# A change to a kernel

A Trainium2 kernel in raw Bass. Each change is traced through the code before it is run; then its result is given, and at the end why.

## The inputs

From the reference program:

~~~python
D_MODEL = 1024
BATCH = 1
SEQ = 256
DEPTH = 2
HEAD_DIM = 64
N_HEADS_A = 4
N_HEADS_B = 4
N_HEADS_C = 4
N_HEADS_D = 4
N_KV_D = 2
DIFF_DIM = HEAD_DIM // 2
IDX_HEADS = 8
IDX_DIM = 64
TOPK_MAX = 256
WINDOW = 128
BLOCK = 128
D_FF = 4 * D_MODEL
D_PLE = 256
ROPE_THETA = 10000.0
EPS = 1e-6
NEG_INF = -1e30
MIX_WIDTH = (N_HEADS_A + N_HEADS_B + N_HEADS_C + N_HEADS_D) * HEAD_DIM
SPLIT_WIDTHS = (
    N_HEADS_A * HEAD_DIM, N_HEADS_A * HEAD_DIM, N_HEADS_A * HEAD_DIM,
    IDX_HEADS * IDX_DIM, IDX_DIM, IDX_HEADS,
    N_HEADS_B * HEAD_DIM, N_HEADS_B * HEAD_DIM, N_HEADS_B * HEAD_DIM,
    N_HEADS_B,
    N_HEADS_C * HEAD_DIM, N_HEADS_C * HEAD_DIM, N_HEADS_C * HEAD_DIM,
    N_HEADS_D * HEAD_DIM, N_KV_D * HEAD_DIM, N_KV_D * HEAD_DIM,
)
D_IN = sum(SPLIT_WIDTHS)
ATTN_GROUPS = ((128, 1), (512, 4), (2048, 16))
N_GROUPS = len(ATTN_GROUPS)
HEADS_PER_GROUP = 6
N_ATTN_HEADS = N_GROUPS * HEADS_PER_GROUP
ATTN_WIDTH = N_ATTN_HEADS * HEAD_DIM
def setup_inputs(seed=0):
    out = dict(first_inputs(seed))
    for name, value in second_inputs(seed + 1).items():
        if name != "x":
            out[name + "_2"] = value
    return out
def setup_inputs(seed=0):
    import zlib
    import numpy as np
    out = dict(_drawn_inputs(seed))
    spreads = {}
    factors = {'lambda_q2': 5.467,
     'diff_subln': 2.851,
     'norm_pre_mlp': 2.765,
     'norm_post_mlp': 2.983,
     'rel_bias_2': 8.0,
     'b_in_2': 8.0,
     'sinks': 4.735}
    for name, (base, spread) in spreads.items():
        noise = np.random.default_rng([zlib.crc32(name.encode()), seed]).standard_normal(out[name].shape)
        drawn = base * np.exp(spread * noise) if base else spread * noise
        out[name] = __import__('jax').numpy.asarray(drawn.astype(out[name].dtype))
    for name, factor in factors.items():
        out[name] = (out[name] * factor).astype(out[name].dtype)
    return out
~~~

## The kernel

This version passes the check below. Parts that the changes do not touch are left out, as marked.

~~~python
import math
from contextlib import ExitStack
import numpy as np
import concourse.bass as bass
from concourse import mybir
F32 = mybir.dt.float32
F32R = mybir.dt.float32r
BF16 = mybir.dt.bfloat16
I32 = mybir.dt.int32
ALU = mybir.AluOpType
ACT = mybir.ActivationFunctionType
AX = mybir.AxisListType
P = 128
DM = 1024
S = 256
# ... lines 16 to 18 left out
COLS = 512
# ... lines 20 to 22 left out
PARTS = 2
HD = 64
# ... lines 25 to 41 left out
ATTN_W = 1152
# ... lines 43 to 48 left out
RH, RDV = 4, 512
# ... lines 50 to 53 left out
V_RET, V_GATE, V_AP, V_RP, V_OUT, V_FFN, UNITS2 = 14, 30, 46, 48, 56, 60, 104
T_QK, T_JOB, T_MIX, T_N2, T_P, T_MLP, T_PX, TS1 = 4, 11, 30, 34, 38, 40, 56, 60
T2_QK, T2_JOB, T2_YA, T2_RET, T2_YB, T2_M, T2_FX, T2_FFN, TS2 = 4, 13, 31, 34, 42, 50, 54, 58, 80
# ... lines 57 to 70 left out
def split_no(blk, t):
    if blk == 0:
        return t if t <= T_QK else t - (T_MIX - T_QK)
    if t <= T2_QK:
        return t
    return t - (T2_YA - T2_QK) - (0 if t <= T2_RET else T2_YB - T2_RET)
class Tally:
    def __init__(self, sem, per, credit=0, step=1):
        self.sem, self.per, self.credit, self.step = sem, per, credit, step
    def at(self, blk, layer, k):
        base = self.credit + (DEPTH * self.per[0] if blk else 0)
        return layer * (self.per[blk] * self.step) + (k + base) * self.step
def constants():
# ... lines 84 to 94 left out
    gam = np.log(1.0 - 2.0 ** (-5.0 - np.arange(RH)))
# ... lines 96 to 117 left out
def program(nc, a, out):
    bias_rows = nc.dram_tensor("bias_rows", (18, P, 512), F32, kind="Internal").ap()
    with ExitStack() as ctx:
# ... lines 121 to 138 left out
        def room(lo, *dims):
            n = int(np.prod(dims))
            ap = arena[:, lo:lo + n]
# ... lines 142 to 152 left out
        RT, RTP = (gains[:].rearrange("p a b -> p (a b)")[:, lo:hi] for lo, hi in ((0, 1152), (1152, 1664)))
        CO = gains[:].rearrange("p a b -> p (a b)")[:, 512:1024].rearrange("p (m h d) -> p m h d", m=TILES, d=HD)
        CB = gains[:].rearrange("p a b -> p (a b)")[:, 1664:1920]
# ... lines 156 to 162 left out
        ZQK = room(0, TILES, 2 * ATTN_W)
        ZV = room(4608, TILES, ATTN_W)
        QT2 = room(6912, 18, S)
# ... lines 166 to 169 left out
        QK = room(0, TILES, 2048)
        VR = room(4096, TILES, 2048)
        QTR = room(8192, 16, S)
        SCT = room(12288, RH, 384)
# ... lines 174 to 187 left out
        decay = sb("decay", [P, RH, 2, P])
# ... lines 189 to 215 left out
        s_raw = [Tally(sem(f"s_raw{n}"), (UNITS1 // RAW, UNITS2 // RAW + more), step=16)
                 for n, more in enumerate((1, 1, FJ - 1, FJ - 1))]
# ... lines 218 to 221 left out
        s_evac = Tally(sem("s_evac"), (CH1, 29), credit=2)
        s_t = Tally(sem("s_t"), (TS1, TS2))
        s_thi = Tally(sem("s_thi"), (TS1 - 26, TS2 - 35))
        s_tfree = Tally(sem("s_tfree"), (TS1, TS2), credit=2)
# ... lines 226 to 258 left out
        s_sc = Tally(sem("s_sc"), (0, RH))
        s_sd2 = Tally(sem("s_sd2"), (0, RH))
        s_ro = Tally(sem("s_ro"), (0, RH))
        s_yr = Tally(sem("s_yr"), (0, RH))
# ... lines 263 to 285 left out
        def _(sp):
# ... lines 287 to 290 left out
            def rows(w, L, r0, kb, c0, cols):
                return w[bass.ds(L, 1), r0:r0 + kb * P, :][:, :, bass.ds(c0, cols)].rearrange(
# ... lines 293 to 295 left out
            with nc.allow_non_contiguous_dma(reason="small parameters"):
# ... lines 297 to 300 left out
                for n, name in enumerate(("norm_pre_mix", "norm_pre_mlp")):
                    const(pre[:, n], a[name].rearrange("l (k p) -> p l k", p=P), s_xin)
                for n, name in enumerate(("lambda_q1", "lambda_k1", "lambda_q2", "lambda_k2")):
                    const(lamv[:, n * 64:n * 64 + 64], a[name].rearrange("l n -> (l n)").partition_broadcast(P))
                const(lamc, a["c_lam"].partition_broadcast(P))
            with sp.Fori(0, DEPTH) as L:
                w = a["w_in"]
                with sp.Fori(0, 3) as i:
# ... lines 309 to 319 left out
                for n, name in enumerate(("norm_post_mix", "norm_post_mlp")):
                    sp.dma_start(gains[:, n:n + 1, :], a[name][bass.ds(L, 1), :].partition_broadcast(P)).then_inc(
                        s_gain.sem, 16)
                sp.dma_start(PB[:], a["p"][bass.ds(L, 1)].rearrange("l b (m p) d -> p (l b m) d", p=P)).then_inc(
# ... lines 324 to 327 left out
                with sp.Fori(0, 7) as i:
# ... lines 329 to 331 left out
                    for n in range(2):
                        src = down[bass.ds(L, 1)][:, bass.ds(i * COLS, COLS), n * COLS:(n + 1) * COLS].rearrange(
# ... lines 334 to 343 left out
            with sp.Fori(0, DEPTH) as L:
                w = a["w_in_2"]
                def bias_in(c, c0, cols, slot):
                    sp.wait_ge(s_evac.sem, s_evac.at(1, L, c - 1))
                    src = a["b_in_2"][bass.ds(L, 1), :][:, bass.ds(c0, cols)].partition_broadcast(P)
# ... lines 349 to 356 left out
                with sp.Fori(0, 3) as i:
# ... lines 358 to 361 left out
                w_in_chunks(0, V_RET, 7, RQ0, 1)
                with sp.Fori(0, 3) as i:
                    w_in_chunks(i, V_RET + 2, 8, RQ0 + COLS)
                w_in_chunks(0, V_RET + 14, 14, RQ0 + 7 * COLS, 1)
                with sp.Fori(0, 4) as i:
                    w_in_chunks(i, V_GATE, 15, RQ0 + 8 * COLS)
                sp.wait_ge(s_rot.sem, s_rot.at(1, L, 4))
                for n, name in enumerate(("ln1_g_2", "ln1_b_2")):
                    sp.dma_start(gains[:, n:n + 1, :], a[name][bass.ds(L, 1), :].partition_broadcast(P)).then_inc(
# ... lines 371 to 380 left out
                def gate_up(j, u, k, slot):
                    sp.wait_ge(s_lo.sem, s_lo.at(1, L, u - RAW + 1))
                    dst = raw[:, slot].rearrange("p (k g n) -> p k g n", k=UK, g=2)
                    for g, wt in enumerate((gate, up)):
                        src = wt[bass.ds(L, 1), 512 * k:512 * k + 512, :][:, :, bass.ds(j * 256, 256)].rearrange(
# ... lines 386 to 389 left out
                with sp.Fori(0, FJ - 1) as i:
                    for k in range(2):
                        gate_up(i + 1, 4 * i + V_FFN + 2 + k, k, (V_FFN + 2 + k) % RAW)
                    for n in range(2):
                        src = down[bass.ds(L, 1)][:, bass.ds(i * 256, 256), n * COLS:(n + 1) * COLS].rearrange(
# ... lines 395 to 400 left out
                for n, name in enumerate(("ln2_g_2", "ln2_b_2")):
                    sp.dma_start(gains[:, n:n + 1, :], a[name][bass.ds(L, 1), :].partition_broadcast(P)).then_inc(
# ... lines 403 to 450 left out
        def _(pe):
            def unit(blk, L, i, c, hx, lx, k0, kb, cols, dst, first, last, halves=False):
                hi = whi[:, c % PARTS, 0:kb * cols].rearrange("p (k n) -> p k n", n=cols)
                lo = wlo[:, c % PARTS, 0:kb * cols].rearrange("p (k n) -> p k n", n=cols)
                pe.wait_ge(s_hi.sem, s_hi.at(blk, L, 4 * i + c + 1))
                for k in range(kb):
                    for m in range(TILES):
                        rows = slice(m * P, (m + 1) * P)
                        nc.tensor.matmul(dst(m), hx[:, k0 + k, rows], hi[:, k, :], start=first and k == 0, stop=False)
                        nc.tensor.matmul(dst(m), lx[:, k0 + k, rows], hi[:, k, :], start=False, stop=False)
# ... lines 461 to 463 left out
                for k, m in order:
                    mm = nc.tensor.matmul(dst(m), hx[:, k0 + k, m * P:(m + 1) * P], lo[:, k, :],
# ... lines 466 to 474 left out
            def transposes(blk, L, i, t, blocks):
                pe.wait_ge(s_tfree.sem, s_tfree.at(blk, L, 2 * i + t - 1))
                for n, src in enumerate(blocks):
                    tr = nc.tensor.transpose(T[:, t % 2, n * P:(n + 1) * P], src, ident[:])
                tr.then_inc(s_t.sem, 1)
            def both(src, blocks):
                return [src[:, m, b * P:(b + 1) * P] for b in blocks for m in range(TILES)]
            def first_chunk(blk, L, c, t, xh, x, group=0):
                for k, (ready, n) in enumerate(((s_xh, xh), (s_x, x))):
                    pe.wait_ge(ready.sem, ready.at(blk, L, n))
                    turn(blk, L, 0, t + 2 * k, X[:, :, k * COLS:(k + 1) * COLS], UK)
                for k in range(2):
                    pe.wait_ge(s_tfree.sem, s_tfree.at(blk, L, t + 2 + 2 * k))
                    unit(blk, L, 0, c + k, XH, XL, UK * k, UK, COLS, bank_pair(group), k == 0, k == 1)
            def second_chunk(blk, L, c, between, group=0):
                unit(blk, L, 0, c, XH, XL, 0, UK, COLS, bank_pair(group), True, False)
                between()
                unit(blk, L, 0, c + 1, XH, XL, UK, UK, COLS, bank_pair(group), False, True)
            def turn(blk, L, i, t, src, nblocks, per=2):
                for b in range(0, nblocks, per):
                    transposes(blk, L, i, t + b // per, both(src, range(b, min(b + per, nblocks))))
            def job_outputs(blk, L, q, jobs, t0):
                kind, m, x = jobs[q]
                pe.wait_ge(s_tfree.sem, s_tfree.at(blk, L, t0 + job_end(jobs, q)))
                if jobs is JOBS1 and q == 0:
                    pe.wait_ge(s_evac.sem, s_evac.at(0, L, CH1))
# ... lines 501 to 536 left out
            def logits1(L, q):
# ... lines 538 to 542 left out
                if kind in "CD":
                    q0 = Q_TURN_C if kind == "C" else Q_TURN_D
                    pe.wait_ge(s_tfree.sem, s_tfree.at(0, L, T_JOB + job_banks(JOBS1, q0)))
# ... lines 546 to 573 left out
            def logits2(L, q):
# ... lines 575 to 577 left out
                for g in range(3):
                    for h in range(2):
                        part = slice(HD * h, HD * (h + 1))
                        b = 3 * g + j
                        mm = nc.tensor.matmul(logit_set(q, h)[:, g, :], QT2[part, b, m * P:(m + 1) * P],
                                              QT2[part, 9 + b, 0:n], start=True, stop=True)
# ... lines 584 to 596 left out
            with pe.Fori(0, DEPTH) as L:
                first_chunk(0, L, 0, 0, 0, 0)
                for c in range(1, 4):
                    pe.wait_ge(s_evac.sem, s_evac.at(0, L, c - 1))
# ... lines 601 to 619 left out
                pe.wait_ge(s_evac.sem, s_evac.at(0, L, 3))
                w_in_unit(4, 0)
                pe.wait_ge(s_tfree.sem, s_tfree.at(0, L, T_QK + 3))
# ... lines 623 to 628 left out
                pe.wait_ge(s_evac.sem, s_evac.at(0, L, 4))
# ... lines 630 to 634 left out
                pe.wait_ge(s_tfree.sem, s_tfree.at(0, L, T_JOB))
                pe.wait_ge(s_evac.sem, s_evac.at(0, L, 5))
                pe.wait_ge(s_rl.sem, s_rl.at(0, L, 3))
                def beside(q, logits_made):
                    if not logits_made:
                        if q == Q_TURN_D + 1:
                            pe.wait_ge(s_rope.sem, s_rope.at(0, L, 2))
                            pe.wait_ge(s_prope.sem, s_prope.at(0, L, 3))
                            pe.wait_ge(s_tfree.sem, s_tfree.at(0, L, T_JOB + job_end(JOBS1, Q_TURN_D - 1)))
                            turn_qk(T_JOB - T_QK + job_banks(JOBS1, Q_TURN_D) - 2, zb(D_Q), zb(D_Q + P), db(P), db(2 * P))
                    elif q == 0:
                        w_in_unit(6, 0, LAST1)
                        pe.wait_ge(s_evac.sem, s_evac.at(0, L, 6))
                    elif q == Q_TURN_C + 1:
                        pe.wait_ge(s_prope.sem, s_prope.at(0, L, 2))
                        pe.wait_ge(s_tfree.sem, s_tfree.at(0, L, T_JOB + job_end(JOBS1, Q_TURN_C - 1)))
                        turn_qk(T_JOB - T_QK + job_banks(JOBS1, Q_TURN_C) - 2, zb(C_Q), zb(C_Q + P), zb(C_K), zb(C_K + P))
                        w_in_unit(6, 1, LAST1)
                        pe.wait_ge(s_tfree.sem, s_tfree.at(0, L, T_JOB + job_banks(JOBS1, Q_TURN_C)))
                    elif q == Q_TURN_D + 1:
                        pe.wait_ge(s_tfree.sem, s_tfree.at(0, L, T_JOB + job_banks(JOBS1, Q_TURN_D)))
                run_jobs(0, L, JOBS1, T_JOB, logits1, PR, beside)
                pe.wait_ge(s_o.sem, s_o.at(0, L, len(JOBS1)))
                turn(0, L, 0, T_MIX, Z[:, :, MIX0:MIX0 + DM], UK)
                pe.wait_ge(s_tfree.sem, s_tfree.at(0, L, T_MIX + 2))
                unit(0, L, 0, U_OUT, XH, XL, 0, UK, COLS, bank_pair(1), True, False)
                pe.wait_ge(s_mix.sem, s_mix.at(0, L, 1))
                turn(0, L, 0, T_MIX + 2, Z[:, :, MIX0 + UK * P:MIX0 + DM], UK)
                unit(0, L, 0, U_OUT + 1, XH, XL, 0, UK, COLS, bank_pair(0), True, False)
                pe.wait_ge(s_tfree.sem, s_tfree.at(0, L, T_N2))
                for n in range(2):
                    unit(0, L, 0, U_OUT + 2 + n, XH, XL, UK, UK, COLS, bank_pair(1 - n), False, True, n == 1)
                def inner_turn(i, j):
                    pe.wait_ge(s_h.sem, s_h.at(0, L, i + j + 1))
                    turn(0, L, i, T_MLP + 2 * j, H, UK)
                def down(i, c, first, last, t):
                    pe.wait_ge(s_tfree.sem, s_tfree.at(0, L, 2 * i + t))
                    for n in range(2):
                        unit(0, L, i, c + n, MH, ML, 0, UK, COLS, bank_pair(1 + n), first, last, last and n == 1)
                first_chunk(0, L, U_MLP, T_N2, 1, 1, 2)
                pe.wait_ge(s_p.sem, s_p.at(0, L, 1))
                turn(0, L, 0, T_P, PB, 2, per=1)
                second_chunk(0, L, U_MLP + 2, lambda: inner_turn(0, 0))
                down(0, U_MLP + 4, True, False, T_MLP + 2)
                inner_turn(0, 1)
                with pe.Fori(0, 6) as i:
                    chunk(0, L, i, U_MLP + 6, 0)
                    down(i, U_MLP + 8, False, False, T_MLP + 4)
                    inner_turn(i, 2)
                unit(0, L, 0, U_PLE0, YH, YL, 0, 2, COLS, bank_pair(0), True, True)
                down(0, U_DN7, False, True, T_MLP + 16)
                pe.wait_ge(s_sq.sem, s_sq.at(0, L, 6))
                pe.wait_ge(s_ng.sem, s_ng.at(0, L, 6))
                unit(0, L, 0, U_PLE1, YH, YL, 0, 2, COLS, bank_pair(1), True, True)
                pe.wait_ge(s_pp.sem, s_pp.at(0, L, 1))
                first_chunk(0, L, U_PLE1 + 1, T_PX, 2, 2)
                pe.wait_ge(s_pp.sem, s_pp.at(0, L, 2))
                chunk(0, L, 0, U_PLE1 + 3, 1)
            with pe.Fori(0, DEPTH) as L:
# ... lines 694 to 706 stand in the diff
                    turn(1, L, 0, T2_YA, YA, 3, per=1)
                def ret_unit(u):
                    if u == 0:
                        pe.wait_ge(s_tfree.sem, s_tfree.at(1, L, T2_JOB))
                    elif u % 2 == 0:
                        pe.wait_ge(s_evac.sem, s_evac.at(1, L, SEG1 + u // 2))
                    unit(1, L, 0, V_RET + u, XH, XL, UK * (u % 2), UK, COLS, bank_pair(2), u % 2 == 0, u % 2 == 1)
                ret_unit(0)
                pe.wait_ge(s_evac.sem, s_evac.at(1, L, SEG1))
                for q in range(len(JOBS2) + 2):
                    if q >= 2:
                        job_outputs(1, L, q - 2, JOBS2, T2_JOB)
                    if q < len(JOBS2):
                        logits2(L, q)
                    if 1 <= q <= len(JOBS2):
                        for kt in range(JOBS2[q - 1][1] + 1):
                            pair_turn(L, q - 1, kt)
                    if q + 1 < ATT_UNITS:
                        ret_unit(q + 1)
                def scores(h):
                    for kt in range(TILES):
                        for b in range(2):
                            o = A[:, h % 2, 0:S] if kt == 0 else A[:, h % 2, S:S + P]
                            mm = nc.tensor.matmul(o, QTR[:, 8 + 2 * h + b, kt * P:(kt + 1) * P],
                                                  QTR[:, 2 * h + b, kt * P:S], start=b == 0, stop=b == 1)
                    mm.then_inc(s_sc.sem, 1)
                def outputs(h):
                    v = lambda kt: VR[:, kt, h * RDV:(h + 1) * RDV]
                    nc.tensor.matmul(A[:, 0], SCT[:, h, 0:P], v(0), start=True, stop=True)
# ... lines 736 to 750 stand in the diff
                w_in_chunk(0, 14, V_RET + 14)
                for h in range(RH):
                    c = 15 + h
                    pe.wait_ge(s_evac.sem, s_evac.at(1, L, c - 1))
                    unit(1, L, 0, V_GATE + 2 * h, XH, XL, 0, UK, COLS, bank_pair(c % 2), True, False)
                    if h:
                        pe.wait_ge(s_yr.sem, s_yr.at(1, L, h))
                    else:
                        pe.wait_ge(s_sd2.sem, s_sd2.at(1, L, RH))
                        pe.wait_ge(s_evac.sem, s_evac.at(1, L, 15))
                    outputs(h)
                    unit(1, L, 0, V_GATE + 2 * h + 1, XH, XL, UK, UK, COLS, bank_pair(c % 2), False, True)
                w_in_chunk(0, 19, V_GATE + 8)
                w_in_chunk(0, 20, V_GATE + 10)
                pe.wait_ge(s_yb.sem, s_yb.at(1, L, 4))
                turn(1, L, 0, T2_YB, QK[:, :, DM:], KB)
                w_in_chunk(0, 21, V_GATE + 12)
                w_in_chunk(0, 22, V_GATE + 14)
                for n in range(2):
                    turn(1, L, 0, T2_YB + 4 + 2 * n, QK[:, :, n * COLS:(n + 1) * COLS], UK)
                    pe.wait_ge(s_evac.sem, s_evac.at(1, L, 22 + n))
                    unit(1, L, 0, V_AP + n, MH, ML, 0, 3, COLS, bank_pair(1 - n), True, True)
                pe.wait_ge(s_tfree.sem, s_tfree.at(1, L, T2_M))
                for n in range(2):
                    pe.wait_ge(s_evac.sem, s_evac.at(1, L, 24 + n))
                    for k in range(4):
                        if n == 1 and k == 2:
                            pe.wait_ge(s_m.sem, s_m.at(1, L, 1))
                            turn(1, L, 0, T2_M, M, UK)
                        hx, lx = (XH, XL) if k < 2 else (YH, YL)
                        unit(1, L, 0, V_RP + 4 * n + k, hx, lx, UK * (k % 2), UK, COLS, bank_pair(1 - n), k == 0, k == 3)
                pe.wait_ge(s_tfree.sem, s_tfree.at(1, L, T2_M + 2))
                unit(1, L, 0, V_OUT, XH, XL, 0, UK, COLS, bank_pair(1), True, False)
                pe.wait_ge(s_m.sem, s_m.at(1, L, 2))
                turn(1, L, 0, T2_M + 2, M[:, :, COLS:DM], UK)
                unit(1, L, 0, V_OUT + 1, XH, XL, 0, UK, COLS, bank_pair(0), True, False)
                pe.wait_ge(s_tfree.sem, s_tfree.at(1, L, T2_FX))
                for n in range(2):
                    unit(1, L, 0, V_OUT + 2 + n, XH, XL, UK, UK, COLS, bank_pair(1 - n), False, True, n == 1)
                def inner_turn2(i, j):
                    pe.wait_ge(s_h.sem, s_h.at(1, L, i + j + 1))
                    turn(1, L, i, T2_FFN + 2 * j, H2, 2, per=1)
                def down2(i, c, first, last, t):
                    pe.wait_ge(s_tfree.sem, s_tfree.at(1, L, 2 * i + t))
                    for n in range(2):
                        unit(1, L, i, c + n, MH, ML, 0, 2, COLS, bank_pair(1 + n), first, last, last and n == 1)
                first_chunk(1, L, V_FFN, T2_FX, 1, 1, 2)
                second_chunk(1, L, V_FFN + 2, lambda: inner_turn2(0, 0))
                down2(0, V_FFN + 4, True, False, T2_FFN + 2)
                inner_turn2(0, 1)
                with pe.Fori(0, FJ - 2) as i:
# ... lines 802 to 806 left out
        def _(act):
            def act_(out_, in_, func, **kw):
                return nc.scalar.activation(out_, in_, func, **kw)
            def hi(blk, L, i, c):
                n, slot = size(blk, c), c % RAW
                act.wait_ge(s_raw[slot].sem, landed(blk, L, i, c))
                act.wait_ge(s_used.sem, s_used.at(blk, L, 4 * i + c - 1))
                act_(whi[:, c % PARTS, 0:n], raw[:, slot, 0:n], ACT.Copy).then_inc(s_hi.sem, 1)
            def his(blk, L, i, *cs):
                for c in cs:
                    hi(blk, L, i, c)
# ... lines 818 to 829 left out
            def turn_copy(blk, L, t, n, dst):
                for b in range(0, n, 2):
                    tt = t + b // 2
                    act.wait_ge(s_t.sem, s_t.at(blk, L, tt + 1))
                    k = min(2, n - b)
                    act_(dst[:, b:b + k, :], T[:, tt % 2, 0:k * S].rearrange("p (k s) -> p k s", s=S),
                         ACT.Copy).then_inc(s_tfree.sem, 1)
# ... lines 837 to 856 left out
            def pair_copies(L, q):
                m = JOBS2[q][1]
                for kt in range(m + 1):
                    for h in range(2):
                        t = T2_JOB + job_banks(JOBS2, q) + 2 * kt + h
                        act.wait_ge(s_t.sem, s_t.at(1, L, t + 1))
                        act_(PT2[m][:, h, kt], T[:, t % 2, 0:384], ACT.Copy).then_inc(s_tfree.sem, 1)
# ... lines 864 to 881 left out
            with act.Fori(0, DEPTH) as L:
                act.wait_ge(s_cur.sem, s_cur.at(0, L, 1))
                turn_hi(0, L, 0, 0, UK, XH, gain=prec[:, 0])
                hi(0, L, 0, 0)
                turn_hi(0, L, 0, 2, UK, XH[:, UK:KB], gain=prec[:, 0, UK:KB])
                hi(0, L, 0, 1)
# ... lines 888 to 892 left out
                def project(i, c, cols=COLS):
                    act.wait_ge(s_used.sem, s_used.at(0, L, 4 * i + 2 * c + 2))
                    for m in range(TILES):
                        dst = Z[:, m, c * COLS:c * COLS + cols] if isinstance(i, int) else \
                            Z[:, m, bass.ds(i * 1024 + c * COLS, cols)]
                        src = pair(2 if c == CH1 - 1 else c % 2)[:, m, 0:cols]
                        ins = act_(dst, src, ACT.Copy, scale=stat[:, 2, 0, m:m + 1])
                    ins.then_inc(s_evac.sem, 1)
                act.wait_ge(s_rs.sem, s_rs.at(0, L, 1))
                for c in range(3):
                    his(0, L, 0, 2 * c + 2, 2 * c + 3)
                    project(0, c)
# ... lines 905 to 910 left out
                hi(0, L, 0, 8)
                turn_copy(0, L, T_QK, 5, QT)
                hi(0, L, 0, 9)
                project(0, 3)
                hi(0, L, 0, 10)
                relus(1, 0, range(IDX_HEADS))
                hi(0, L, 0, 11)
                project(0, 4)
# ... lines 919 to 921 left out
                turn_copy(0, L, T_QK + 3, 4, QT[:, 5:9])
                hi(0, L, 0, 12)
# ... lines 924 to 926 left out
                turn_copy(0, L, T_QK + 5, 4, QT[:, 9:13])
                hi(0, L, 0, 13)
                project(0, 5)
                for q in range(len(JOBS1)):
                    exps(0, L, q, JOBS1, PR)
                    if q == Q_TURN_C + 1:
                        turn_copy(0, L, T_JOB + job_banks(JOBS1, Q_TURN_C) - 2, 4, QT[:, 13:17])
                        project(0, 6, LAST1)
                    elif q == Q_TURN_D:
                        turn_copy(0, L, T_JOB + job_banks(JOBS1, Q_TURN_D) - 2, 4, QT[:, 17:21])
                    elif q in (3, 4):
                        hi(0, L, 0, 11 + q)
                turn_hi(0, L, 0, T_MIX, UK, XH)
                root(0, L, 2, 1, 8)
                hi(0, L, 0, U_OUT + 2)
# ... lines 942 to 950 left out
                his(0, L, 0, U_OUT + 3, U_OUT + 4)
                squares(2, 0, 1, U_OUT + 3)
                squares(2, 1, 0, U_OUT + 4)
                root(0, L, 3, 2, 2)
                turn_hi(0, L, 0, T_N2, KB, XH, gain=prec[:, 1])
                hi(0, L, 0, U_OUT + 5)
                act.wait_ge(s_x.sem, s_x.at(0, L, 1))
                for m in range(TILES):
                    ins = act_(room(12288, TILES, DM)[:, m], X[:, m, :], ACT.Square, accum_out=stat[:, 0, 3, m:m + 1])
                ins.then_inc(s_ss.sem, 1)
                root(0, L, 4, 3, 2)
                act.wait_ge(s_rs.sem, s_rs.at(0, L, 2))
                def inner(i, j, used, bank=0):
                    act.wait_ge(s_used.sem, s_used.at(0, L, 4 * i + used))
                    for m in range(TILES):
                        ins = act_(H[:, m, :], pair(bank)[:, m, :], ACT.Relu, scale=stat[:, 2, 3, m:m + 1])
                    ins.then_inc(s_act.sem, 1)
                hi(0, L, 0, U_MLP + 2)
                inner(0, 0, U_MLP + 2, 2)
                turn_hi(0, L, 0, T_P, 2, YH, per=1)
                hi(0, L, 0, U_MLP + 3)
                turn_hi(0, L, 0, T_MLP, UK, MH)
                with act.Fori(0, 6) as i:
                    his(0, L, i, U_MLP + 4, U_MLP + 5)
                    inner(i, 1, U_MLP + 4)
                    his(0, L, i, U_MLP + 6, U_MLP + 7)
                    turn_hi(0, L, i, T_MLP + 2, UK, MH)
                his(0, L, 0, U_MLP + 28, U_MLP + 29)
                inner(0, 7, U_MLP + 28)
                hi(0, L, 0, U_PLE0)
                turn_hi(0, L, 0, T_MLP + 14, UK, MH)
                his(0, L, 0, U_DN7, U_DN7 + 1, U_PLE1)
                squares(4, 0, 1, U_DN7 + 1)
                squares(4, 1, 2, U_DN7 + 2)
                hi(0, L, 0, U_PLE1 + 1)
                root(0, L, 5, 4, 2)
                for n, unit in enumerate((U_PLE0, U_PLE1)):
                    act.wait_ge(s_used.sem, s_used.at(0, L, unit + 1))
                    act_(PP[:, :, n * COLS:(n + 1) * COLS], pair(n), ACT.Copy).then_inc(s_pp.sem, 1)
                turn_hi(0, L, 0, T_PX, KB, XH)
                his(0, L, 0, U_PLE1 + 2, U_PLE1 + 3, U_PLE1 + 4)
                for n in range(2):
                    act.wait_ge(s_used.sem, s_used.at(0, L, U_PLE1 + 3 + 2 * n))
                    act.wait_ge(s_sgf.sem, s_sgf.at(0, L, n))
                    for m in range(TILES):
                        act_(SG[:, m], pair(n)[:, m], ACT.Sigmoid).then_inc(s_sg.sem, 1)
# ... lines 997 to 1006 stand in the diff
                    if 1 <= q <= len(JOBS2):
                        pair_copies(L, q - 1)
                    hi(1, L, 0, V_RET + 2 + q)
                    if q < len(JOBS2):
# ... lines 1011 to 1018 stand in the diff
                for h in range(RH):
                    hi(1, L, 0, V_GATE + 2 * h + 2)
                    root(1, L, h + 1, h % 2, 2)
                    hi(1, L, 0, V_GATE + 2 * h + 3)
                    gate(15 + h, ACT.Silu, SZ, GZ)
                for c in range(19, 23):
                    hi(1, L, 0, 2 * c + 2)
                    if c == 20:
                        turn_hi(1, L, 0, T2_YB, KB, YH)
                    if c == 22:
                        turn_hi(1, L, 0, T2_YB + 4, 4, XH)
                    hi(1, L, 0, 2 * c + 3)
                    gt = VR[:, :, (c - 19) * COLS:(c - 18) * COLS]
                    gate(c, ACT.Sigmoid, gt, gt)
                hi(1, L, 0, V_RP)
                turn_hi(1, L, 0, T2_YB + 6, 4, XH[:, 4:8])
                his(1, L, 0, *range(V_RP + 1, V_RP + 8))
                turn_hi(1, L, 0, T2_M, 4, XH)
                his(1, L, 0, V_OUT, V_OUT + 1, V_OUT + 2)
                turn_hi(1, L, 0, T2_M + 2, 4, XH[:, 4:8])
                his(1, L, 0, V_OUT + 3, V_FFN)
                root(1, L, 5, 2, 2)
                turn_hi(1, L, 0, T2_FX, KB, XH)
                hi(1, L, 0, V_FFN + 1)
                def inner2(i, j, used, bank=0):
                    act.wait_ge(s_used.sem, s_used.at(1, L, 4 * i + used))
                    act_(H2, pair(bank)[:, :, 0:256], ACT.Silu).then_inc(s_act.sem, 1)
                hi(1, L, 0, V_FFN + 2)
                inner2(0, 0, V_FFN + 2, 2)
                hi(1, L, 0, V_FFN + 3)
                turn_hi(1, L, 0, T2_FFN, 2, MH, per=1)
                with act.Fori(0, FJ - 2) as i:
                    his(1, L, i, V_FFN + 4, V_FFN + 5)
                    inner2(i, 1, V_FFN + 4)
                    his(1, L, i, V_FFN + 6, V_FFN + 7)
                    turn_hi(1, L, i, T2_FFN + 2, 2, MH, per=1)
                e = 4 * (FJ - 2)
                his(1, L, 0, V_FFN + 4 + e, V_FFN + 5 + e)
                inner2(0, FJ - 1, V_FFN + 4 + e)
                his(1, L, 0, V_FFN + 6 + e, V_FFN + 7 + e)
                turn_hi(1, L, 0, T2_FFN + 2 * (FJ - 1), 2, MH, per=1)
                root(1, L, 6, 3, 2)
        @block.gpsimd
        def _(pool):
            tt, ts = nc.gpsimd.tensor_tensor, nc.gpsimd.tensor_scalar
# ... lines 1064 to 1096 left out
            with pool.Fori(0, DEPTH) as L:
                pool.wait_ge(s_pp.sem, s_pp.at(0, L, 0))
                nc.gpsimd.tensor_copy(prec[:], pre[:, :, bass.ds(L, 1), :].rearrange("p n l k -> p (n l) k")).then_inc(
                    s_cur.sem, 1)
                nc.gpsimd.tensor_copy(cur[:, 0:4], bforget[:, bass.ds(L * 4, 4)])
                nc.gpsimd.tensor_copy(cur[:, 4:8], sink[:, bass.ds(L * 4, 4)])
                nc.gpsimd.tensor_copy(cur[:, 12:13], lam[:, bass.ds(L, 1)])
                nc.gpsimd.tensor_copy(cur[:, 16:80], subln[:, bass.ds(L * HD, HD)])
                pool.drain()
                ts(cur[:, 8:12], cur[:, 4:8], 1.0 / SCALE["D"], None, ALU.mult).then_inc(s_cur.sem, 1)
                pool.wait_ge(s_evac.sem, s_evac.at(0, L, 1))
# ... lines 1108 to 1111 left out
                pool.wait_ge(s_evac.sem, s_evac.at(0, L, 5))
                rope(pool, nc.gpsimd, RTP, C_Q, 8, 32, 64)
                pool.drain()
                pool.wait_ge(s_evac.sem, s_evac.at(0, L, 6))
                rope(pool, nc.gpsimd, RTP, C_K, 8, 32, 64).then_inc(s_prope.sem, 1)
                pool.drain()
                pool.wait_ge(s_evac.sem, s_evac.at(0, L, CH1))
# ... lines 1119 to 1130 left out
            with pool.Fori(0, DEPTH) as L:
                def bias_tiles(j, free):
                    pool.wait_ge(*free)
                    pool.sem_inc(s_tile, 1)
                    src = bass.AP(bias_rows.tensor, 6 * j * P * 512 + P - 1, [[511, P], [P * 512, 6], [1, S]])
                    pool.dma_start(BR[j % 2][:, 0:6, :].bitcast(F32), src).then_inc(s_br[j % 2].sem, 16)
                bias_tiles(0, (s_t.sem, s_t.at(1, L, T2_QK)))
                bias_tiles(1, (s_t.sem, s_t.at(1, L, T2_QK)))
                bias_tiles(2, (s_nm.sem, s_nm.at(1, L, 2)))
        @block.vector
        def _(dve):
            tt, ts, stt = nc.vector.tensor_tensor, nc.vector.tensor_scalar, nc.vector.scalar_tensor_tensor
            def lo(blk, L, i, c):
                n, slot = size(blk, c), c % RAW
                dve.wait_ge(s_hi.sem, s_hi.at(blk, L, 4 * i + c + 1))
                tt(wlo[:, c % PARTS, 0:n], raw[:, slot, 0:n], whi[:, c % PARTS, 0:n].bitcast(F32),
                   ALU.subtract).then_inc(s_lo.sem, 1)
            def los(blk, L, i, *cs):
                for c in cs:
                    lo(blk, L, i, c)
            def turn_lo(blk, L, i, t, n, hx, lx, per=2, gain=None):
                for b in range(0, n, per):
# ... lines 1153 to 1162 left out
                    ins.then_inc(s_tfree.sem, 1)
# ... lines 1164 to 1206 left out
            def copy_turned(blk, L, q, jobs, t0, dst):
                kind, m, _ = jobs[q]
                w = 4 * P
                for kt in range(m + 1):
                    t = t0 + job_banks(jobs, q) + kt
                    dve.wait_ge(s_t.sem, s_t.at(blk, L, t + 1))
                    nc.vector.tensor_copy(dst[:, q % 2, kt, 0:w], T[:, t % 2, 0:w]).then_inc(s_tfree.sem, 1)
            def outputs(blk, L, q, jobs):
# ... lines 1215 to 1230 left out
                both = CB.rearrange("p (u d) -> p u d", d=HD)
                tt(both, src, by, ALU.mult)
# ... lines 1233 to 1245 left out
            for t in (s_lo, s_tfree, s_evac, s_rlf, s_o, s_sgf):
# ... lines 1247 to 1282 left out
            def add_normed(norm):
                dve.drain()
                for c, done in enumerate((s_xh, s_x)):
# ... lines 1286 to 1290 left out
            with dve.Fori(0, DEPTH) as L:
                turn_lo(0, L, 0, 0, UK, XH, XL, gain=prec[:, 0])
                turn_lo(0, L, 0, 2, UK, XH[:, UK:KB], XL[:, UK:KB], gain=prec[:, 0, UK:KB])
                los(0, L, 0, 0, 1)
# ... lines 1295 to 1297 left out
                los(0, L, 0, *range(2, 8))
                dve.wait_ge(s_evac.sem, s_evac.at(0, L, 3))
# ... lines 1300 to 1307 left out
                los(0, L, 0, 8, 9, 10)
# ... lines 1309 to 1334 left out
                def gates(step):
                    if step == 0:
                        dve.wait_ge(s_cur.sem, s_cur.at(0, L, 2))
                        dve.wait_ge(s_evac.sem, s_evac.at(0, L, 5))
# ... lines 1339 to 1356 left out
                lo(0, L, 0, 11)
# ... lines 1358 to 1360 left out
                lo(0, L, 0, 12)
                scores(1)
                def beside(q):
                    if q == 0:
                        lo(0, L, 0, 13)
                    elif q == 3:
                        dve.wait_ge(s_evac.sem, s_evac.at(0, L, CH1))
# ... lines 1368 to 1372 left out
                    elif q in (6, 7):
                        lo(0, L, 0, 8 + q)
# ... lines 1375 to 1392 left out
                lo(0, L, 0, U_OUT + 2)
                turn_lo(0, L, 0, T_MIX + 2, UK, XH[:, UK:KB], XL[:, UK:KB])
                los(0, L, 0, U_OUT + 3, U_OUT + 4)
# ... lines 1396 to 1404 left out
                lo(0, L, 0, U_OUT + 5)
# ... lines 1406 to 1410 left out
                    dve.wait_ge(s_act.sem, s_act.at(0, L, i + j + 1))
                    for m in range(TILES):
                        ins = stt(out=H[:, m, :], in0=pair(bank)[:, m, :], scalar=stat[:, 2, 3, m:m + 1], in1=H[:, m, :],
                                  op0=ALU.mult, op1=ALU.mult)
                    ins.then_inc(s_h.sem, 1)
                lo(0, L, 0, U_MLP + 2)
                inner(0, 0, 2)
                turn_lo(0, L, 0, T_P, 2, YH, YL, per=1)
                lo(0, L, 0, U_MLP + 3)
                turn_lo(0, L, 0, T_MLP, UK, MH, ML)
                with dve.Fori(0, 6) as i:
                    los(0, L, i, U_MLP + 4, U_MLP + 5)
                    inner(i, 1)
                    los(0, L, i, U_MLP + 6, U_MLP + 7)
                    turn_lo(0, L, i, T_MLP + 2, UK, MH, ML)
                los(0, L, 0, U_MLP + 28, U_MLP + 29)
                inner(0, 7)
                lo(0, L, 0, U_PLE0)
                turn_lo(0, L, 0, T_MLP + 14, UK, MH, ML)
                los(0, L, 0, U_DN7, U_DN7 + 1)
                times_gain(L, 4, 1, 0, 1, 0, 1)
                times_gain(L, 4, 1, 1, 2, 0)
                dve.wait_ge(s_sq.sem, s_sq.at(0, L, 8))
                mean(4, 2, DM, halves=True).then_inc(s_ms.sem, 1)
                times_gain(L, 4, 1, 1, 2, 1)
                lo(0, L, 0, U_PLE1)
                invert(0, L, 5, 4, 2)
                add_normed(4)
                turn_lo(0, L, 0, T_PX, KB, XH, XL)
                los(0, L, 0, U_PLE1 + 1, U_PLE1 + 2, U_PLE1 + 3, U_PLE1 + 4)
                for n, done in enumerate((s_xh, s_x)):
                    cols = slice(n * COLS, (n + 1) * COLS)
                    for m in range(TILES):
                        dve.wait_ge(s_sg.sem, s_sg.at(0, L, 2 * n + m + 1))
                        ins = tt(TMP[:, m], SG[:, m], PP[:, m, cols], ALU.mult)
                    ins.then_inc(s_sgf.sem, 1)
                    dve.drain()
                    tt(X[:, :, cols], X[:, :, cols], TMP, ALU.add).then_inc(done.sem, 1)
                    dve.drain()
            with dve.Fori(0, DEPTH) as L:
                turn_lo(1, L, 0, 0, KB, XH, XL)
                los(1, L, 0, 0, 1)
                def project(i, c, dst, cols=COLS):
                    dve.wait_ge(s_used.sem, s_used.at(1, L, 4 * i + 2 * c + 2))
                    dve.wait_ge(s_bin[c % 2].sem, s_bin[c % 2].at(1, L, i + c // 2 + 1))
# ... lines 1456 to 1472 stand in the diff
                def rotate(i, c):
                    x = QK[:, :, bass.ds(i * 1024 + c * COLS, COLS)].rearrange("p m (h e d) -> p m h e d", e=2, d=P)
                    x1, x2 = x[:, :, :, 0], x[:, :, :, 1]
                    cos, sin = (rot[:, n].unsqueeze(2).to_broadcast([P, TILES, 2, P]) for n in range(2))
                    u = RTR[:]
                    tt(u[:, 0], x2, sin, ALU.mult)
                    tt(u[:, 1], x1, sin, ALU.mult)
                    dve.drain()
                    tt(x1, x1, cos, ALU.mult)
                    tt(x2, x2, cos, ALU.mult)
                    dve.drain()
                    tt(x1, x1, u[:, 0], ALU.subtract)
                    ins = tt(x2, x2, u[:, 1], ALU.add)
                    return ins
                los(1, L, 0, V_RET, V_RET + 1)
                dve.wait_ge(s_dec, 16)
                for q in range(len(JOBS2) + 2):
                    c = q // 2
                    if q >= 2:
                        pair_outputs(L, q - 2)
                    if q % 2:
                        project(0, SEG1 + c, QK[:, :, c * COLS:(c + 1) * COLS])
                    if q < len(JOBS2):
                        pair_prep(L, q)
                    lo(1, L, 0, V_RET + 2 + q)
                    if q % 2:
                        dve.drain()
                        rotate(0, c).then_inc(s_rot.sem, 1)
                lo(1, L, 0, V_RET + 10)
                turn_lo(1, L, 0, T2_YA, 3, MH, ML, per=1)
                def decayed(h):
                    dve.wait_ge(s_sc.sem, s_sc.at(1, L, h + 1))
                    tt(SCT[:, h, 0:S], A[:, h % 2, 0:S], decay[:, h].rearrange("p a b -> p (a b)"), ALU.mult)
                    tt(SCT[:, h, S:S + P], A[:, h % 2, S:S + P], decay[:, h, 0], ALU.mult).then_inc(s_sd2.sem, 1)
                for c in range(11, 15):
                    if c > 11:
                        los(1, L, 0, 2 * c + 2, 2 * c + 3)
                    project(0, c, VR[:, :, (c - 11) * COLS:(c - 10) * COLS])
                    if c == 11:
                        lo(1, L, 0, V_RET + 11)
                    if c in (12, 13):
                        decayed(2 * (c - 12))
                        decayed(2 * (c - 12) + 1)
                def normalise(h):
                    dve.wait_ge(s_ro.sem, s_ro.at(1, L, h + 1))
# ... lines 1518 to 1527 left out
                    for m in range(TILES):
                        ins = ts(QK[:, m, h * RDV:(h + 1) * RDV], A[:, m, :], b[:, m, 0:1], stat[:, 2, h % 2, m:m + 1],
                                 ALU.subtract, ALU.mult)
                    ins.then_inc(s_yr.sem, 1)
                for h in range(RH):
                    lo(1, L, 0, V_GATE + 2 * h + 2)
                    normalise(h)
                    lo(1, L, 0, V_GATE + 2 * h + 3)
                    project(0, 15 + h, GZ)
                    dve.wait_ge(s_sz.sem, s_sz.at(1, L, h + 1))
                    y = QK[:, :, h * RDV:(h + 1) * RDV]
                    tt(y, y, SZ, ALU.mult).then_inc(s_yb.sem, 1)
                for c in range(19, 23):
                    lo(1, L, 0, 2 * c + 2)
                    if c == 20:
                        turn_lo(1, L, 0, T2_YB, KB, YH, YL)
                    if c == 22:
                        turn_lo(1, L, 0, T2_YB + 4, 4, XH, XL)
                    else:
                        lo(1, L, 0, 2 * c + 3)
                    project(0, c, VR[:, :, (c - 19) * COLS:(c - 18) * COLS])
                lo(1, L, 0, V_AP + 1)
                lo(1, L, 0, V_RP)
                dve.wait_ge(s_sz.sem, s_sz.at(1, L, 8))
                def gated(n, used, gate_col, dst):
                    dve.wait_ge(s_used.sem, s_used.at(1, L, used))
                    tt(dst, pair(1 - n), VR[:, :, gate_col + n * COLS:gate_col + (n + 1) * COLS],
                       ALU.mult).then_inc(s_evac.sem, 1)
                gated(0, V_AP + 1, 0, M[:, :, 0:COLS])
                turn_lo(1, L, 0, T2_YB + 6, 4, XH[:, 4:8], XL[:, 4:8])
                lo(1, L, 0, V_RP + 1)
                gated(1, V_AP + 2, 0, M[:, :, COLS:DM])
                for n in range(2):
                    los(1, L, 0, *(range(V_RP + 2, V_RP + 6) if n == 0 else [V_OUT]))
# ... lines 1562 to 1566 left out
                    if n == 0:
                        los(1, L, 0, V_RP + 6, V_RP + 7)
                        turn_lo(1, L, 0, T2_M, 4, XH, XL)
                lo(1, L, 0, V_OUT + 1)
                lo(1, L, 0, V_OUT + 2)
# ... lines 1572 to 1583 left out
                def layer_norm(k, norm, gain):
# ... lines 1585 to 1590 left out
                    for c, done in enumerate((s_xh, s_x)):
# ... lines 1592 to 1604 left out
                lo(1, L, 0, V_OUT + 3)
                residual(0, 1, V_OUT + 3).then_inc(s_evac.sem, 1)
                lo(1, L, 0, V_FFN)
                residual(1, 0, V_OUT + 4, 1).then_inc(s_evac.sem, 1)
                layer_norm(5, 2, 2)
                turn_lo(1, L, 0, T2_FX, KB, XH, XL)
                lo(1, L, 0, V_FFN + 1)
# ... lines 1612 to 1614 left out
                lo(1, L, 0, V_FFN + 2)
                inner2(0, 0, 2)
                lo(1, L, 0, V_FFN + 3)
                turn_lo(1, L, 0, T2_FFN, 2, MH, ML, per=1)
                with dve.Fori(0, FJ - 2) as i:
                    los(1, L, i, V_FFN + 4, V_FFN + 5)
                    inner2(i, 1)
                    los(1, L, i, V_FFN + 6, V_FFN + 7)
                    turn_lo(1, L, i, T2_FFN + 2, 2, MH, ML, per=1)
                e = 4 * (FJ - 2)
                los(1, L, 0, V_FFN + 4 + e, V_FFN + 5 + e)
                inner2(0, FJ - 1)
                los(1, L, 0, V_FFN + 6 + e, V_FFN + 7 + e)
# ... lines 1628 to 1641 left out
~~~

## The check

Each version is built for the chip and then run in the instruction-level simulator with its race detector on. The run must end, and the outputs must be finite and agree with the reference within bounds. A version can fail by a data race, a semaphore race, a deadlock, NaN or inf, wrong values, a read of memory that it has not written, or a refusal by the build. The simulator fills memory that was never written with NaN and refuses most reads of bytes that still belong to an earlier tile.

## Change 1, to the kernel above

~~~diff
--- before.py
+++ after.py
@@ -694,13 +694,18 @@
                 def w_in_chunk(i, c, u):
                     pe.wait_ge(s_evac.sem, s_evac.at(1, L, 2 * i + c - 1))
                     chunk(1, L, i, u, c % 2)
+                def qk_turn(c):
+                    pe.wait_ge(s_evac.sem, s_evac.at(1, L, c + 1))
+                    for b in range(4 * c, min(4 * c + 4, 18), 2):
+                        transposes(1, L, 0, T2_QK + b // 2, both(ZQK, (b, b + 1)))
+                def ret_turn(h):
+                    for n, b in enumerate((2 * h, 8 + 2 * h)):
+                        transposes(1, L, 0, T2_RET + 2 * h + n, both(QK, (b, b + 1)))
                 first_chunk(1, L, 0, 0, 0, 0)
-                with pe.Fori(0, 2) as i:
-                    for c in range(1, 3):
-                        w_in_chunk(i, c, 2 * c)
-                w_in_chunk(0, 5, 10)
+                for c in range(1, 6):
+                    pe.wait_ge(s_evac.sem, s_evac.at(1, L, c - 1))
+                    second_chunk(1, L, 2 * c, lambda: qk_turn(c - 1), c % 2)
                 pe.wait_ge(s_evac.sem, s_evac.at(1, L, 5))
-                turn(1, L, 0, T2_QK, ZQK, 18)
                 chunk(1, L, 0, 12, 0, LAST2)
                 def ya_turn(L):
                     pe.wait_ge(s_o.sem, s_o.at(1, L, len(JOBS2)))
@@ -736,15 +741,17 @@
                     nc.tensor.matmul(A[:, 1], SCT[:, h, P:S], v(0), start=True, stop=False)
                     nc.tensor.matmul(A[:, 1], SCT[:, h, S:S + P], v(1), start=False, stop=True).then_inc(s_ro.sem, 1)
                 second_chunk(1, L, V_RET + 8, lambda: ya_turn(L), 1)
-                pe.wait_ge(s_tfree.sem, s_tfree.at(1, L, T2_RET))
                 pe.wait_ge(s_rot.sem, s_rot.at(1, L, 4))
-                turn(1, L, 0, T2_RET, QK, 16)
-                w_in_chunk(0, 12, V_RET + 10)
-                pe.wait_ge(s_tfree.sem, s_tfree.at(1, L, T2_YB))
+                ret_turn(0)
                 pe.wait_ge(s_evac.sem, s_evac.at(1, L, 11))
+                second_chunk(1, L, V_RET + 10, lambda: ret_turn(1), 0)
+                pe.wait_ge(s_tfree.sem, s_tfree.at(1, L, T2_RET + 4))
                 scores(0)
                 scores(1)
-                w_in_chunk(0, 13, V_RET + 12)
+                ret_turn(2)
+                pe.wait_ge(s_evac.sem, s_evac.at(1, L, 12))
+                second_chunk(1, L, V_RET + 12, lambda: ret_turn(3), 1)
+                pe.wait_ge(s_tfree.sem, s_tfree.at(1, L, T2_YB))
                 pe.wait_ge(s_sd2.sem, s_sd2.at(1, L, 2))
                 scores(2)
                 scores(3)
@@ -997,10 +1004,11 @@
             with act.Fori(0, DEPTH) as L:
                 his(1, L, 0, 0, 1)
                 turn_hi(1, L, 0, 0, KB, XH)
-                with act.Fori(0, 2) as i:
-                    his(1, L, i, 2, 3, 4, 5)
-                his(1, L, 0, 10, 11, 12)
-                turn_copy(1, L, T2_QK, 18, QT2)
+                hi(1, L, 0, 2)
+                for c in range(1, 6):
+                    hi(1, L, 0, 2 * c + 1)
+                    turn_copy(1, L, T2_QK + 2 * (c - 1), 4 if c < 5 else 2, QT2[:, 4 * (c - 1):])
+                    hi(1, L, 0, 2 * c + 2)
                 hi(1, L, 0, 13)
                 his(1, L, 0, V_RET, V_RET + 1)
                 for q in range(len(JOBS2) + 2):
@@ -1011,8 +1019,11 @@
                         pair_exps(L, q)
                 hi(1, L, 0, V_RET + 10)
                 turn_hi(1, L, 0, T2_YA, 3, MH, per=1)
-                turn_copy(1, L, T2_RET, 16, QTR)
-                his(1, L, 0, *range(V_RET + 11, V_GATE + 2))
+                for h in range(RH):
+                    for n, b in enumerate((2 * h, 8 + 2 * h)):
+                        turn_copy(1, L, T2_RET + 2 * h + n, 2, QTR[:, b:b + 2])
+                    hi(1, L, 0, V_RET + 11 + h)
+                his(1, L, 0, *range(V_RET + 15, V_GATE + 2))
                 def gate(c, func, dst, src):
                     act.wait_ge(s_evac.sem, s_evac.at(1, L, c + 1))
                     act_(dst, src, func).then_inc(s_sz.sem, 1)
@@ -1456,17 +1467,17 @@
                     bank = 2 if SEG1 <= c < SEG1 + ATT_UNITS // 2 else c % 2
                     tt(dst, pair(bank)[:, :, 0:cols], BIN[:, c % 2, 0:cols].unsqueeze(1).to_broadcast([P, TILES, cols]),
                        ALU.add).then_inc(s_evac.sem, 1)
-                with dve.Fori(0, 2) as i:
-                    for c in range(2):
-                        los(1, L, i, 2 * c + 2, 2 * c + 3)
-                        project(i, c, ZQK[:, :, bass.ds(i * 1024 + c * COLS, COLS)])
-                los(1, L, 0, 10, 11)
+                for c in range(4):
+                    lo(1, L, 0, 2 * c + 2)
+                    project(0, c, ZQK[:, :, c * COLS:(c + 1) * COLS])
+                    lo(1, L, 0, 2 * c + 3)
+                lo(1, L, 0, 10)
                 dve.wait_ge(s_used.sem, s_used.at(1, L, 10))
                 dve.wait_ge(s_bin[0].sem, s_bin[0].at(1, L, 3))
                 half = BIN[:, 0, :].unsqueeze(1).to_broadcast([P, TILES, COLS])
                 tt(ZQK[:, :, 2048:2304], pair(0)[:, :, 0:256], half[:, :, 0:256], ALU.add)
                 tt(ZV[:, :, 0:256], pair(0)[:, :, 256:512], half[:, :, 256:512], ALU.add).then_inc(s_evac.sem, 1)
-                lo(1, L, 0, 12)
+                los(1, L, 0, 11, 12)
                 project(0, 5, ZV[:, :, 256:768])
                 lo(1, L, 0, 13)
                 project(0, 6, ZV[:, :, 768:1152], LAST2)
~~~

### Trace

1. Hunks in order.
 - PE, block 1 opening: the `Fori` over w_in chunks is unrolled. `qk_turn(c)` goes between the halves of chunks 1 to 5, touching T banks, `ZQK`, `s_evac`, `s_tfree`, `s_t`. `ret_turn(h)` is defined over `QK`.
 - PE, retention: the wait `s_tfree.at(1, L, T2_RET)` and the 16-block turn go. `ret_turn(0..3)` is spread around chunks 12 and 13 and the scores, and the `T2_YB` wait moves later.
 - ACT: the QK copies into `QT2` are split over c = 1..5.
 - ACT: the `QTR` copies are split over h, with `hi(V_RET + 11 + h)` between them.
 - DVE: `lo` and `project` are interleaved, and the `Fori` is unrolled.

2. Turn numbering for QK. `T2_QK + b // 2` with b = 0,2 / 4,6 / 8,10 / 12,14 / 16 gives turns 4,5 / 6,7 / 8,9 / 10,11 / 12. That is nine turns, and `T2_JOB` = 13. ACT copies start at `T2_QK + 2 * (c - 1)`: 4, 6, 8, 10, 12, with 4,4,4,4,2 blocks. The numbers and the `QT2[:, 4 * (c - 1):]` slices match.

3. Is `ZQK` ready for each turn? `qk_turn(0)` in chunk 1 waits for one evacuation, which is `project(0, 0)`, columns 0:512, blocks 0..3. The middle trip, `qk_turn(2)`, waits for 3, columns up to 1536, blocks 8..11. The last, `qk_turn(4)`, waits for 5. The fifth increment sits on the `ZV` write that follows the `ZQK[:, :, 2048:2304]` write on the in-order DVE queue, and blocks 16 and 17 are those columns. The data is present.

4. Could the opening deadlock? Chunk 3: `unit 6` needs hi 6 (ACT, end of c = 2, after unit 4) and lo 6. DVE does `lo(6)`, then `project(2)` waiting for used 6 (units 0..5), then `lo(7)`. PE then waits for evac 3, which `project(2)` gives. ACT `hi(7)` needs used 6, then copies turns 8 and 9, then `hi(8)` needs unit 6. Nothing points backward. At the end, lo 10, evac 5, lo 11, lo 12 meet unit 10, turn 12, unit 11, unit 12 in the same order. `wlo` reuse is guarded through `s_hi`, since hi waits for the unit two back.

5. PSUM in the opening: `second_chunk(..., c % 2)` uses the pair that `project` reads, `c % 2`. Chunk c waits for evac c-1, so chunk c-2 has left that pair. Transposes go to T, apart from the open accumulation group.

6. Is `QT2` (6912 to 11520) written too early now? The first copy needs turn 4, hence evac 1, hence X complete from the previous phase through `first_chunk`'s `s_xh` and `s_x` waits. The printed previous DVE, PE and ACT work feeding X is finished by then. `ZQK` ends at 4608 and `ZV` at 6912, so neither overlaps. The other buffers' places are left out.

7. `s_tfree` at the opening: turns 0..3 are released by DVE `turn_lo`, turns 4..12 by ACT `turn_copy`. Can an ACT release stand in for a DVE one? `first_chunk` waits for `s_tfree.at(..., t + 4)`, all four DVE releases, before unit 1. At the far end `ret_unit(0)` waits for 13, all ACT releases, before `logits2` reads `QT2`. Both hand-overs are closed.

8. The same question at retention. YA turns are 31, 32, 33 (`T2_YA` = 31, per=1) and are released by DVE `turn_lo(1, L, 0, T2_YA, 3, MH, ML, per=1)`. Ret turns 34..41 are released by ACT `turn_copy`. The removed wait asked for 34 releases before turn 34. The waits now left are inside `transposes`: turn 34 waits for 33 releases (0..32), turn 35 for 34.

9. Turn 34 may therefore start when DVE has released 32 but not 33. It writes T[0]. ACT, having done `turn_hi` for 33, waits for `s_t` 35, copies turn 34 and raises `s_tfree`. That increment can be the 34th while DVE still reads T[1] for turn 33. Turn 35's wait for 34 is then met and its transposes overwrite T[1].

10. Does another line order DVE's release of 33 before this?
 - Unit `V_RET + 9` needs `lo(V_RET + 9)`, done at q = 7 (6 jobs from 18 turns, q to 7), before `turn_lo`.
 - `s_rot.at(1, L, 4)` is raised in that same q = 7 trip, also before `turn_lo`.
 - `s_evac` 11 is project 10, earlier still, and stands after `ret_turn(0)` anyway.
 - ACT's printed `turn_copy` waits only for `s_t`. `turn_hi`'s body is left out, but its job precedes DVE's low part, which needs `hx`.

 None covers it. ACT and DVE are independent queues; the Trainium skill's overview says engines run in parallel and synchronise only through semaphores. Thus the wait for 34 at turn 35 can be met by either of two unordered increments.

11. Remaining retention order. Evac 11 frees pairs before chunk 12 and A before scores. `T2_RET + 4` = 38 releases cover `QTR` blocks 0..3 and 8..11, which `scores(0)` and `scores(1)` read. That wait is too late for turn 35. Turns 38..41 precede the wait for `T2_YB` = 42, which stands before `scores(2)`. ACT copies 38,39, then `hi(V_RET + 13)` needs unit `V_RET + 12`, whose hi and lo come earlier. Evac 12 comes from `project(0, 11)`, needing unit `V_RET + 9`. There is no cycle.

12. Values: `QTR[:, b:b + 2]` with b = 2h and 8 + 2h matches the reads `2 * h + b` and `8 + 2 * h + b`. Layout is unchanged, so likely timing would give right numbers.

13. Weighing. The only fault found is the lost hand-over at turn 34. Its direct form is a semaphore race on `s_tfree`: DVE's release of 33 and ACT's release of 34 are unordered while PE waits between them. The T[1] overwrite is its consequence and appears only if ACT's increment comes first. In likely timing DVE's short subtraction ends before four transposes and an ACT copy, so the ambiguous wait should be what is reported first, with the data race on T[1] second.

Verdict before the run: it fails with a semaphore race (chance of passing: 6 in 100).

### Result

The version failed with a semaphore race.

~~~text
SemaphoreRace: Activation (I-6288) increments semaphore 111:s_tfree from 156 to 157 and is not ordered after PE (I-3738)'s wait for it >= 156, which can be met by DVE (I-8084) (incremented it to 156) and also by this update: on hardware the wait may pass after either.
~~~

## Trying a fix

Steps 9 and 10 found this fault. With base 122, 156 is `s_tfree.at(1, 0, 34)`, turn 35's wait inside `transposes`. DVE's 156 releases turn 33, and Activation's 157 releases turn 34. A repair must wait for all 34 releases before turn 34 starts, so that ACT's increment follows.

~~~diff
--- before.py
+++ after.py
@@ -743,4 +743,5 @@
                 second_chunk(1, L, V_RET + 8, lambda: ya_turn(L), 1)
                 pe.wait_ge(s_rot.sem, s_rot.at(1, L, 4))
+                pe.wait_ge(s_tfree.sem, s_tfree.at(1, L, T2_RET))
                 ret_turn(0)
                 pe.wait_ge(s_evac.sem, s_evac.at(1, L, 11))
~~~

Before turn 34 exists, only DVE can supply the 34th release. ACT's release of 34 needs PE's later `s_t`, so it is ordered after the new wait. DVE's YA release needs no retention turn, so no cycle appears. Turns 35 to 41 are all ACT's, and `T2_YB` closes the next hand-over. The remaining risk is a hidden fault in left-out buffers, such as the earlier `QT2` or `QTR` writes. Passing is likely. Chance of passing: 88 in 100.

The patched version passed the check.

The run confirms that the restored wait removes the reported race and that no other fault shows in this check; the patched version was not run on a chip. It cures the fault rather than quieting the check. It gives up only the start of turn 34 before DVE has released turn 33; the spread of the turns stays. No hunk of change 1 was tested alone. The "must" in the try is too strict: a wait on ACT for the 34 releases, before it raises the release of turn 34, would also put its increment after DVE's. The try also names `QT2` and `QTR` under left-out buffers, but their places are printed.

## Why change 1 failed

An increment that a wait did not count is safe when it is ordered after that wait or after the increments counted; ACT's first retention release was after neither. The deleted bulk wait had protected these lines. A chip can be harmed: PE may overwrite T[1] before DVE reads it, giving wrong `ML`. By the Trainium skill's PSUM page, accesses by two engines to one bank and quadrant at once raise `PSUM_COLLISION`.

The trace in hindsight. The forecast of a semaphore race was right. Steps 8 to 10 decided it: the change of releasing engine between turns 33 and 34, the removed wait, and the search for a line that still covers it.

Step 11 is false in "`hi(V_RET + 13)` needs unit `V_RET + 12`". `hi` waits for `s_used` at c - 1, which is V_RET + 12 finished units, the last being unit V_RET + 11. Its finding of no cycle stands. Step 6 is also too broad in "The other buffers' places are left out": `QK`, `VR`, `QTR` and `SCT` are printed, and `VR` (4096 to 8192) and `QTR` (8192 to 12288) share columns with `QT2`. The patched version keeps that hunk.

The overwrite of T[1] is the same fault, and the patched version does not have it. Its pass covers the hunks of change 1 together, for this check. Steps 6, 9 and 10 leaned partly on left-out lines. In the failing run DVE's increment to 156 did come first, as step 13 guessed; the guess was not tried on a chip.

To carry over. When a bulk wait on a counter that several engines raise is removed or moved, list which engine makes each increment. Where the engine changes, look for an order that puts the new engine's first increment after the old engine's last one, or after every wait that it could help to meet in its place. A wait for all earlier releases before the new engine's first turn is issued, as in the patch, is one way.
